# A change to a kernel

A Trainium2 kernel in raw Bass. Each change is traced through the code before it is run; then its result is given, and at the end why.

## The inputs

From the reference program:

~~~python
D_MODEL = 1024
BATCH = 1
SEQ = 1024
DEPTH = 1
GRID_W = 64
MIX_WIDTH = D_MODEL
NA_HEADS = 8
NA_HEAD_DIM = 64
NA_WIDTH = NA_HEADS * NA_HEAD_DIM
NA_WIN_R = 8
NA_WIN_C = 16
NA_QCB = 16
NA_KCB = 32
NA_NCB = GRID_W // NA_QCB
HG_HEADS = 4
HG_DK = 128
HG_DV = 128
HG_FDIM = HG_HEADS * HG_DK
HG_WIDTH = HG_HEADS * HG_DV
HG_CHUNK = 64
D_FF = 4 * D_MODEL
RMS_EPS = 1e-6
SPLIT_SIZES = (NA_WIDTH, NA_WIDTH, NA_WIDTH, HG_FDIM, HG_FDIM, HG_FDIM, HG_WIDTH, HG_WIDTH)
D_IN_PROJ = 3 * NA_WIDTH + 3 * HG_FDIM + 2 * HG_WIDTH
kernel_name = "hybrid_natten_hgrn2_encoder_block"
_drawn_inputs = setup_inputs
def setup_inputs(seed: int = 0) -> dict:
    key = jax.random.key(seed)
    ks = jax.random.split(key, 14)
    f32 = jnp.float32
    nrm = lambda k, shape, s: jax.random.normal(k, shape, f32) * s
    return {
        "x": jax.random.normal(ks[0], (BATCH, SEQ, D_MODEL), f32),
        "w_in": nrm(ks[1], (DEPTH, D_MODEL, D_IN_PROJ), D_MODEL ** -0.5),
        "w_out": nrm(ks[2], (DEPTH, MIX_WIDTH, D_MODEL), MIX_WIDTH ** -0.5),
        "attn_norm_w": 1.0 + nrm(ks[3], (DEPTH, D_MODEL), 0.02),
        "mlp_norm_w": 1.0 + nrm(ks[4], (DEPTH, D_MODEL), 0.02),
        "q_norm_w": 1.0 + nrm(ks[5], (DEPTH, NA_HEAD_DIM), 0.02),
        "k_norm_w": 1.0 + nrm(ks[6], (DEPTH, NA_HEAD_DIM), 0.02),
        "rpb": nrm(ks[7], (DEPTH, NA_HEADS, 2 * NA_WIN_R - 1, 2 * NA_WIN_C - 1), 0.02),
        "hg_norm_w": 1.0 + nrm(ks[8], (DEPTH, HG_DV), 0.02),
        "lb_fwd": 1.0 + nrm(ks[9], (DEPTH + 1, HG_FDIM), 0.1),
        "lb_bwd": 1.0 + nrm(ks[10], (DEPTH + 1, HG_FDIM), 0.1),
        "w_up": nrm(ks[11], (DEPTH, D_MODEL, D_FF), D_MODEL ** -0.5),
        "w_down": nrm(ks[12], (DEPTH, D_FF, D_MODEL), D_FF ** -0.5),
    }
def setup_inputs(seed=0):
    import zlib
    import numpy as np
    out = dict(_drawn_inputs(seed))
    spreads = {}
    factors = {'attn_norm_w': 3.204,
     'mlp_norm_w': 10.432,
     'q_norm_w': 8.0,
     'k_norm_w': 8.0,
     'rpb': 64.0,
     'hg_norm_w': 6.439}
    for name, (base, spread) in spreads.items():
        noise = np.random.default_rng([zlib.crc32(name.encode()), seed]).standard_normal(out[name].shape)
        drawn = base * np.exp(spread * noise) if base else spread * noise
        out[name] = __import__('jax').numpy.asarray(drawn.astype(out[name].dtype))
    for name, factor in factors.items():
        out[name] = (out[name] * factor).astype(out[name].dtype)
    return out
~~~

## The kernel

This version passes the check below. Parts that the changes do not touch are left out, as marked.

~~~python
from contextlib import ExitStack
import numpy as np
import concourse.bass as bass
from concourse import mybir
F32 = mybir.dt.float32
F32R = mybir.dt.float32r
U8 = mybir.dt.uint8
I32 = mybir.dt.int32
ALU = mybir.AluOpType
ACT = mybir.ActivationFunctionType
P = 128
D = 1024
S = 1024
KT = D // P
TT = S // P
HALF = 512
NA_HEADS, NA_DIM = 8, 64
PAIRS = NA_HEADS // 2
GRID = 64
NG, NB = 4, 4
BAND = 32
BAND_START = [0, 8, 24, 32]
# ... lines 23 to 44 left out
GATE_MIN = -41.0
RING, STAGE = 4, 2
# ... lines 47 to 56 left out
SET_BANK = (4, 5, 6, 7, 4, 5, 6, 7, 1, 5, 3, 7, 1, 5, 0, 1, 5, 0, 1, 5, 0, 1, 5, 0, 5, 0, 0, 1)
# ... lines 58 to 60 left out
UP_BANK = {1: 0, 2: 0, 6: 1, 7: 2, 4: 2, 5: 3, 3: 3}
# ... lines 62 to 66 left out
C_Q, C_K, C_V, C_HQ, C_FF, C_FB, C_HV, C_HG = [512 * i for i in range(8)]
M_HG, M_NA = 0, NHALF * P
M_END = M_NA + 3 * BIAS_ROWS * BAND
def shape_tables():
# ... lines 71 to 82 left out
    for k, n in enumerate([0, 1, 3]):
        first = np.clip(16 * n + c - 8, 0, GRID - 16) - BAND_START[n]
# ... lines 85 to 92 left out
def weight_tiles():
    order = [("in", C_V + P * c) for c in range(4)]
    for p in range(PAIRS):
        order += [("in", C_Q + P * p), ("in", C_K + P * p)]
    order += [("in", C_HV + P * c) for c in range(4)]
    for h in range(HG_HEADS):
        order += [("in", c + P * h) for c in (C_FF, C_FB, C_HQ)]
# ... lines 100 to 113 stand in the diff
    for h in range(HG_HEADS):
        u += [(k, h, i) for k in ("ff", "fb", "hq") for i in range(2)]
    u += [("hg", h, i) for h in range(HG_HEADS) for i in range(2)]
    return u
UNITS = proj_units()
# ... lines 119 to 125 stand in the diff
FIRST_HEAD = list(range(UNIT[("ff", 0, 0)], UNIT[("hq", 0, 1)] + 1))
PIECES = 10
_steps = [(u, k) for u in range(UNIT[("hq", 0, 1)] + 1, len(UNITS)) for k in range(KT)]
_totals = [6 * KT, 6 * KT, 7 * KT, 7 * KT]
_counts = [[n * (i + 1) // PIECES - n * i // PIECES for i in range(PIECES)] for n in _totals]
UNIT_STEPS = [[[_steps.pop(0) for _ in range(n)] for n in c] for c in _counts]
assert not _steps
HEAD_UNITS = [[[u for u, k in p if k == KT - 1] for p in head] for head in UNIT_STEPS]
BY_ACT = ("hv", "hq")
HEAD_PARTS = 2 * NHALF
def bank_uses(n, by_act):
    return sum((UNITS[i][0] in BY_ACT) == by_act for i in range(n + 1))
def hybrid_block(nc, x, w_in, w_out, attn_norm_w, mlp_norm_w, q_norm_w, k_norm_w, rpb, hg_norm_w,
                 lb_fwd, lb_bwd, w_up, w_down, tables, masks, out):
    ctx = ExitStack()
    with ctx:
        def sem(name):
            return ctx.enter_context(nc.semaphore(name))
# ... lines 144 to 148 left out
        uT_hi = place("uT_hi", [P, KT, S], F32R)
        uT_lo = place("uT_lo", [P, KT, S], F32R)
        w_hi = place("w_hi", [P, RING, 1024], F32R)
        w_lo = place("w_lo", [P, RING, 1024], F32R)
        stage = place("stage", [P, STAGE, 1024], F32)
        tab = place("tab", [P, 3 * P], F32)
        hg_mask = place("hg_mask", [P, NHALF, P], U8, 1)
        norm_w = place("norm_w", [P, 2, KT], F32)
# ... lines 157 to 168 left out
        one_col = place("one_col", [P, 1], F32)
        work = at[0]
        ident, head_mean, all_mean = tab[:, 0:P], tab[:, P:2 * P], tab[:, 2 * P:3 * P]
        q_tiles = place("q_tiles", [P, 2, 2, NG, NB, P], F32R)
# ... lines 173 to 178 left out
        pT_lo = place("pT_lo", [P, 2, 384], F32R)
        bias = place("bias", [P, BIAS_ROWS, BAND], F32)
        rpb_win = place("rpb_win", [P, 12 * RPB_PITCH], F32)
        na_mask = place("na_mask", [P, 3, BIAS_ROWS, BAND], U8, 1)
# ... lines 183 to 190 stand in the diff
        k_both = place("k_both", [P, S], F32)
        forget = place("forget", [P, 2 * S + 8], F32)
        at[0] = work + TT * 512 * 4 + 4 * S * 4
        near_keys = place("near_keys", [P, 3, S], F32)
        far_keys = place("far_keys", [P, 2, S], F32)
        h_gate = place("h_gate", [P, S], F32)
        tmp = place("tmp", [P, 2, HALF], F32)
        gate_t = place("gate_t", [P, HALF], F32)
# ... lines 199 to 204 left out
        BWD, FWD = 0, 1
# ... lines 206 to 258 left out
        first = int(nc.sbuf_base) + 31 & ~31
# ... lines 260 to 297 left out
        def acc_part(p, t):
            i, half = {0: (0, 0), 1: (1, 1), 2: (0, 1), 3: (0, 1), 4: (1, 1), 5: (0, 0), 6: (1, 0)}[p]
            return acc[i][:, t, HALF * half:HALF * half + HALF]
        A11, S1, S2, S4, S3, A12, A22, A21 = range(8)
        def act_part(j, i):
            return u_tok[:, TT - 1, HALF:D] if (j, i) == (1, A22) else abuf[:, i, :]
        na_back = nc.alloc_sbuf_tensor_at("na_back", [P, PAIRS, S], F32, offset=work + TT * 512 * 4)
        assert max(end_attention + 8192, end_hgrn, end_mlp) <= int(nc.sbuf_usable_end), (
            end_attention, end_hgrn, end_mlp, int(nc.sbuf_usable_end))
        bank = [ctx.enter_context(nc.psum_tensor(f"bank{i}", [P, HALF], F32)) for i in range(8)]
        v_dram = [nc.dram_tensor(f"v_dram{i}", [S, 512], F32).ap() for i in range(2)]
        na_dram = nc.dram_tensor("na_dram", [PAIRS * P, S], F32).ap()
        h_dram = nc.dram_tensor("h_dram", [S, D], F32).ap()
        a_dram = nc.dram_tensor("a_dram", [UPS * 7 * P, HALF], F32).ap()
        tab_load = sem("tab_load")
        norm_load = sem("norm_load")
# ... lines 314 to 319 stand in the diff
        dve_own = sem("dve_own")
        sq_done = sem("sq_done")
        u_ready = sem("u_ready")
        uT_done = sem("uT_done")
        uT_act = sem("uT_act")
        uT_dve = sem("uT_dve")
        proj_done = sem("proj_done")
        act_freed = sem("act_freed")
        dve_freed = sem("dve_freed")
        unit_act = sem("unit_act")
# ... lines 330 to 333 left out
        v_stored = [sem(f"v_stored{i}") for i in range(2)]
# ... lines 335 to 415 left out
        cleared = sem("cleared")
# ... lines 417 to 429 left out
        FIRST_QK = UNIT[("q", 0, 0)]
        heads = (slice(0, 64), slice(64, 128))
        def freed(n):
            by_act = UNITS[n][0] in BY_ACT
            return (act_freed if by_act else dve_freed), bank_uses(n, by_act)
# ... lines 435 to 438 left out
        def qk_count(n):
            return sum({"q": 4, "k": 1}[UNITS[i][0]] for i in range(FIRST_QK, n + 1))
# ... lines 441 to 449 left out
            eng.wait_ge(na_store, 16 * PAIRS)
            eng.wait_ge(pv_done, NG * STEPS)
        def out_bank(i, bank0):
# ... lines 453 to 458 stand in the diff
            return q_tiles[heads[h], p % 2, part, g, :, 64 * h:64 * h + 64].rearrange("p n (r c) -> p r n c", c=16)
        def q_source(g2, h):
            return qk_t[heads[h], 2, 256 * g2:256 * g2 + 256].rearrange("p (r n c) -> p r n c", n=NB, c=16)
# ... lines 462 to 467 left out
        def _(sp):
            x_v = x.rearrange("b (t p) d -> p (b t) d", p=P)
            def load_x(t):
                sp.dma_start(x_tok[:, t, :], x_v[:, t, :]).then_inc(x_load[t], 16)
            def load_parameters():
                with nc.allow_non_contiguous_dma(reason="small parameter vectors"):
# ... lines 474 to 477 left out
                    for i, src in enumerate((lb_fwd, lb_bwd)):
                        for r in range(2):
                            sp.dma_start(lb_raw[:, i, r, :], src[r].rearrange("(h d) -> d h", d=P)).then_inc(c_load, 16)
            w_in_v = w_in.rearrange("o (k p) n -> p (o k) n", p=P)
# ... lines 482 to 485 left out
            def load_bias_window(p):
                if p >= 1:
                    sp.wait_ge(bias_done, 9 * p)
                for h in range(2):
                    for r in range(4):
                        src = rpb[2 * p + h, :, 3 - r:15 - r, :].rearrange("c r v -> c (r v)")
                        sp.dma_start(rpb_win[64 * h + 16 * r:64 * h + 16 * r + 16, :], src).then_inc(rpb_load, 16)
            def load_band(s):
# ... lines 494 to 496 left out
                for i, dst in enumerate((v_hi, v_lo)):
                    for r in range(4):
                        src = v_dram[i].rearrange("(g r c) e -> r c g e", r=4, c=GRID)[
# ... lines 500 to 520 stand in the diff
                    if (s + 1) % NB == 0 and (s + 1) // NB < PAIRS:
                        load_bias_window((s + 1) // NB)
                    load_band(s)
                if n == N_IN + RING:
# ... lines 525 to 527 left out
                    sp.wait_ge(decayed, key_step(HG_HEADS - 1, 0))
                    sp.wait_ge(na_store, 16 * PAIRS)
                    sp.dma_start(na_back[:, :, :], na_dram.rearrange("(f p) s -> p f s", p=P)).then_inc(na_load, 16)
                if n == N_IN + RING + 1:
# ... lines 532 to 539 stand in the diff
                                 w_in_v[:, :, where:where + P]).then_inc(w_load[n % STAGE], 16)
                else:
                    sp.dma_start(dst, w_out_v[where]).then_inc(w_load[n % STAGE], 16)
            def load_up(j):
                for f in range(2):
                    if j == 0:
                        sp.wait_ge(w_split, 2 * (N_TILES - 1 + f))
# ... lines 547 to 551 left out
                    sp.dma_start(up_raw(j, f).rearrange("p (k c) -> p k c", k=KT),
# ... lines 553 to 622 left out
                for t in range(4):
                    sp.wait_ge(summed, 28 * (DOWNS - 1) + 4 * (5 + i) + t + 1)
                    sp.dma_start(out_v[4 * i + t], acc[i][:, t, :]).then_inc(out_store, 16)
            sp.wait_ge(h_store, 16 * TT)
# ... lines 627 to 634 stand in the diff
            def split(i, loaded, used, turn):
                pool.wait_ge(w_load[i % STAGE], loaded)
                if used is not None:
                    pool.wait_ge(w_used, used)
                pool.tensor_tensor(w_hi[:, i, :], stage[:, i % STAGE, :],
                                   one_col[:, 0:1].to_broadcast([P, 1024]), ALU.mult).then_inc(w_split, 1)
                pool.wait_ge(w_split, turn + 1)
# ... lines 642 to 657 stand in the diff
                else:
                    pool.wait_ge(proj_done, len(UNITS))
                    hi, lo = w_late[:, n % 2, 0, :], w_late[:, n % 2, 1, :]
                pool.tensor_tensor(hi, stage[:, n % STAGE, :], one_col[:, 0:1].to_broadcast([P, 1024]),
                                   ALU.mult).then_inc(w_split, 1)
                pool.wait_ge(w_split, 2 * n + 1)
                pool.tensor_tensor(lo, stage[:, n % STAGE, :], hi.bitcast(F32), ALU.subtract).then_inc(w_split, 1)
            def up_lo(n):
                pool.wait_ge(x_hi, n + 1)
                pool.tensor_tensor(ring_part(w_lo, n), up_operand(*UP_SEQ[n]), ring_part(w_hi, n).bitcast(F32), ALU.subtract).then_inc(x_lo, 1)
            def token_sums(t):
                pool.wait_ge(u_ready, TT + 4 + t + 1)
                pool.wait_ge(y_turned, 4)
                low, high = u_tok[:, t, 0:HALF], u_tok[:, 4 + t, 0:HALF]
                pool.tensor_tensor(low, high, low, ALU.subtract).then_inc(t13_sum, 1)
                pool.wait_ge(t13_sum, 2 * t + 1)
                pool.tensor_tensor(high, u_tok[:, 4 + t, HALF:D], high, ALU.subtract).then_inc(t13_sum, 1)
# ... lines 675 to 683 left out
            for m in range(SLOTS):
                pool.wait_ge(b_hi, m + 1)
                pool.tensor_tensor(split_of(m, 1), a_raw[:, m % 4, :, :], split_of(m, 0).bitcast(F32),
                                   ALU.subtract).then_inc(b_lo, 1)
        @block.scalar
        def _(act):
            own = [0]
            def step(ins):
                ins.then_inc(act_own, 1)
                own[0] += 1
# ... lines 694 to 700 stand in the diff
                step(act.activation(rstd[:, norm, t:t + 1], ssq[:, norm, t:t + 1], ACT.Ln,
# ... lines 702 to 712 stand in the diff
                cols = slice(part * HALF, part * HALF + HALF)
                if kind in ("v", "hv", "hq"):
                    act.wait_ge(proj_done, n + 1)
# ... lines 716 to 725 stand in the diff
                        act.wait_ge(score_done, NG * NB * (PAIRS - 1))
                    act.activation(h_v[:, part, 256 * what:256 * what + 256], b[:, 0:256], ACT.Copy).then_inc(act_freed, 1)
                elif kind == "hq":
                    if what:
                        act.wait_ge(q_ready, 2 * what)
                        act.wait_ge(*level_done(what - 1, 0, 1))
                    act.activation(h_q[:, cols], b[:, :], ACT.Copy).then_inc(act_freed, 1)
                elif kind in ("ff", "fb"):
                    d = {"ff": FWD, "fb": BWD}[kind]
                    act.wait_ge(*freed(n))
                    step(act.activation(gate_t[:, :], gate_t[:, :], ACT.Exp, scale=-1.0))
                    step(act.activation(gate_t[:, :], gate_t[:, :], ACT.Ln, bias=one_col[:, 0:1]))
                    step(act.activation(gate_t[:, :], gate_t[:, :], ACT.Exp, scale=-1.0))
                    if what >= 2:
                        act.wait_ge(kT_done, 4 * (what - 1))
                    if what:
                        act.wait_ge(*level_done(what - 1, 1, 1))
                        act.wait_ge(*queries_moved(what - 1, 0, 1))
                        act.wait_ge(far_moved, key_step(what - 1, 0))
                        act.wait_ge(decayed, key_step(what - 1, 0))
                    for odd in range(2):
                        dst = (far(what) if odd == (d == FWD) else near(0))[:, cols]
                        act.activation(dst[:, odd::2], gate_t[:, odd::2], ACT.Identity,
                                       scale=lb_neg[:, 1 - d, what:what + 1],
                                       bias=lb_rest[:, 1 - d, what:what + 1]).then_inc(unit_act, 1)
                    act.activation(forget_of(d)[:, cols], gate_t[:, :], ACT.Identity,
                                   scale=lb_rest[:, 1 - d, what:what + 1],
                                   bias=lb[:, 1 - d, what:what + 1]).then_inc(unit_act, 1)
# ... lines 754 to 769 left out
            def qk_hi(n):
                kind, p, part = UNITS[n]
# ... lines 772 to 874 left out
            def keep_p1(j):
# ... lines 876 to 878 left out
                act.activation(s1[:, j % 2, :], bank[4 * (j % 2)][:, :], ACT.Copy).then_inc(p1_kept, 1)
# ... lines 880 to 894 left out
            def down_weights(m):
# ... lines 896 to 902 left out
                act.activation(down_slot(w_hi, m), down_operand(m), ACT.Copy).then_inc(v_hi_done, 1)
            def down_acts(m):
                act.wait_ge(b_raw[m % 4], 16 * (m // 4 + 1))
                if m < 4:
                    act.wait_ge(up_used, UP_AT[(UPS - 1, 1 if m < 2 else 6)] + 1)
                else:
# ... lines 909 to 929 stand in the diff
                qk_square(n)
                qk_root(n)
                qk_hi(n)
            qk_square(BEFORE - 2)
            for s in range(-2, STEPS):
                qk = BEFORE + s if -2 <= s <= 9 else None
# ... lines 936 to 940 left out
                values = [UNIT[("hv", 0, 0)] + i for i in VALUE_UNITS.get(s, ())]
# ... lines 942 to 1059 left out
        def _(dve):
            own = [0]
            def step(ins):
                ins.then_inc(dve_own, 1)
                own[0] += 1
                dve.wait_ge(dve_own, own[0])
            def normalise_tokens(norm, t):
                dve.wait_ge(sq_done, TT * norm + t + 1)
                if norm == 0:
                    dve.tensor_scalar(x_tok[:, t, :], x_tok[:, t, :], rstd[:, 0, t:t + 1], None, ALU.mult).then_inc(u_ready, 1)
                else:
                    dve.wait_ge(row_load, 16)
                    dve.scalar_tensor_tensor(u_tok[:, t, :], resid[:, t, :], rstd[:, 1, t:t + 1], w_row[:, :],
                                             ALU.mult, ALU.mult).then_inc(u_ready, 1)
            def take_set(g):
                dve.wait_ge(y_hi, g + 1)
                if SETS[g // 4] == 3:
                    dve.wait_ge(h_store, 16 * TT)
# ... lines 1078 to 1093 stand in the diff
                if kind in ("ff", "fb", "hg"):
                    dve.wait_ge(proj_done, n + 1)
                    dve.wait_ge(unit_act, act_hands(n))
                    if UNITS[n - 1][0] == "hg":
                        dve.wait_ge(*freed(n - 1))
                    ins = dve.tensor_scalar(gate_t[:, :], bank[n % 2][:, :], GATE_MIN, None, ALU.max)
                    if kind == "hg":
                        ins.then_inc(unit_dve, 1)
                    else:
                        ins.then_inc(dve_freed, 1)
            def gated_part(h, part):
                n = 2 * h + part
                cols = slice(part * HALF, part * HALF + HALF)
                dve.wait_ge(o_norm, n + 1)
                dve.wait_ge(*freed(UNIT[("hg", h, part)]))
                y = mixer_tile(PAIRS + h)[:, 4 * part:4 * part + 4, :]
                dve.tensor_tensor(y, y, h_gate[:, cols].rearrange("p (c i) -> p c i", i=P), ALU.mult).then_inc(y_done, 1)
            def finish_gate(n):
                kind, what, part = UNITS[n]
                cols = slice(part * HALF, part * HALF + HALF)
                if kind == "hg":
                    dve.wait_ge(unit_act, act_hands(n) + 1)
                    if what:
                        dve.wait_ge(y_done, 2 * what - 1 + part)
                    dve.tensor_tensor(h_gate[:, cols], bank[n % 2][:, :], gate_t[:, :], ALU.mult).then_inc(dve_freed, 1)
                    if what < HG_HEADS - 1:
                        gated_part(what, part)
            def qk_product(n):
                c = "qk".index(UNITS[n][0])
                dve.wait_ge(unit_act, act_hands(n) + 1)
# ... lines 1124 to 1127 left out
            def qk_lo(n):
                kind, p, part = UNITS[n]
                dve.wait_ge(*freed(n))
                dve.wait_ge(unit_act, act_hands(n + 1))
                if kind == "k":
                    cols = slice(part * HALF, part * HALF + HALF)
# ... lines 1134 to 1226 left out
            def chain_states(h):
# ... lines 1228 to 1230 left out
                for d in range(2):
                    for j in range(2):
                        chunks = (((0, 1, 2, 3), (4, 5, 6)), ((7, 6, 5, 4), (3, 2, 1)))[d][j]
                        dve.wait_ge(upd_done, 4 * h + 2 * d + j + 1)
                        for k, c in enumerate(chunks):
                            src = bank[4 + 2 * d + j][:, P * k:P * k + P]
                            dst = state[:, d, c - d, :]
                            if c == (0, 7)[d]:
                                ins = dve.tensor_copy(dst, src)
                            else:
                                last = state[:, d, c - 1 if d == 0 else c, :]
                                ins = dve.scalar_tensor_tensor(dst, last, chunk_decay(1 - d, c), src, ALU.mult, ALU.add)
                            if k < len(chunks) - 1:
                                step(ins)
                        ins.then_inc(st_done, 1)
                        dve.wait_ge(st_done, 4 * h + 2 * d + j + 1)
            def head_result(h):
                for part in range(2):
# ... lines 1249 to 1251 left out
                    dve.scalar_tensor_tensor(y, bank[6 + part][:, :].rearrange("p (c i) -> p c i", i=P), gnorm[:, 0:1],
                                             tmp[:, part, :].rearrange("p (c i) -> p c i", i=P),
                                             ALU.mult, ALU.mult).then_inc(o_norm, 1)
            def mixer_lo(b):
                for f in range(FBLK):
                    k = FBLK * b + f
                    dve.wait_ge(m_hi, k + 1)
                    hi, lo, src = mixed[b][:, 0, f, :], mixed[b][:, 1, f, :], mixer_tile(k)
                    if b >= 2:
                        hi, lo = (a.rearrange("p (c i) -> p c i", i=P) for a in (hi, lo))
# ... lines 1262 to 1282 stand in the diff
            dve.wait_ge(lb_exp, 1)
            step(dve.tensor_scalar(lb[:, :, :], lb[:, :, :], BIG, 1.0, ALU.min, ALU.add))
            step(dve.reciprocal(lb[:, :, :], lb[:, :, :]))
            step(dve.tensor_scalar(lb_rest[:, :, :], lb[:, :, :], -1.0, 1.0, ALU.mult, ALU.add))
            step(dve.tensor_scalar(lb_neg[:, :, :], lb[:, :, :], 1.0, None, ALU.subtract))
            dve.tensor_scalar(qk_w[:, 0:1], qk_w[:, 0:1], -float(NA_DIM) ** -0.5, None, ALU.mult).then_inc(params, 1)
            dve.wait_ge(params, 1)
            for n in range(FIRST_QK, BEFORE - 2):
                qk_product(n)
                qk_lo(n)
            for s in range(-2, STEPS + 1):
                qk = BEFORE + s if -2 <= s <= 9 else None
# ... lines 1295 to 1496 left out
        def _(pe):
            def product(dst, a, b, first=True, last=True, skip=False):
                pe.matmul(dst, a[0], b[0], start=first, stop=False, skip_group_check=skip)
                pe.matmul(dst, a[0], b[1], start=False, stop=False, skip_group_check=skip)
# ... lines 1501 to 1515 stand in the diff
                if p in (1, 2):
                    pe.wait_ge(u_ready, TT + 4)
                elif p == 3:
                    pe.wait_ge(u_ready, TT + 8)
# ... lines 1520 to 1533 left out
                    pe.wait_ge(added, 48)
                for t in range(4):
                    at_ = col + P * k
                    ins = pe.transpose(bank[SET_BANK[g]][:, P * t:P * t + P], u_tok[:, t0 + t, at_:at_ + P], ident)
# ... lines 1538 to 1554 stand in the diff
                        w = [t[:, r:r + 2, P * k:P * k + P] for t in ring]
                        dst = b[:, 0:256]
                        first = pe.matmul(dst, a[0], w[0], start=k == 0, stop=False)
                        if k == 0 and done:
                            first.then_inc(w_used, done)
                        pe.matmul(dst, a[0], w[1], start=False, stop=False)
                        ins = pe.matmul(dst, a[1], w[0], start=False, stop=k == KT - 1)
# ... lines 1562 to 1568 stand in the diff
                        u = [t[:, k, part * HALF:part * HALF + HALF] for t in uT]
                        first = pe.matmul(b[:, :], w[0], u[0], start=k == 0, stop=False)
                        if k == 0 and done:
                            first.then_inc(w_used, done)
                        pe.matmul(b[:, :], w[0], u[1], start=False, stop=False)
                        ins = pe.matmul(b[:, :], w[1], u[0], start=False, stop=k == KT - 1)
                if ks[-1] == KT - 1:
                    ins.then_inc(proj_done, 1)
            def take_steps(steps):
                for n in sorted({n for n, _ in steps}):
                    projection(n, [k for m, k in steps if m == n])
            def qk_average(n):
                pe.wait_ge(qk_sq, n - FIRST_QK + 1)
                if n > FIRST_QK:
                    pe.wait_ge(unit_act, act_hands(n - 1) + 1)
                pe.matmul(bank[7][:, :], head_mean, qk_t[:, 0, :], start=True, stop=True).then_inc(qk_mean, 1)
            def score_tiles(s, groups):
# ... lines 1586 to 1589 left out
                for g in groups:
# ... lines 1591 to 1594 left out
                    cols = slice(BAND_START[n], BAND_START[n] + BAND)
# ... lines 1596 to 1598 left out
            def transpose_probs(s, kg):
# ... lines 1600 to 1603 left out
                for j, g in enumerate(KG_GROUPS[kg]):
                    at = TILE_OFF[g] + P * (kg - KG0[g])
                    ins = pe.transpose(bank[4 + i % 2][:, P * j:P * j + P], probs[:, s % 2, at:at + P], ident)
# ... lines 1607 to 1620 left out
            def level(h, i):
                for cg in range(2):
# ... lines 1623 to 1637 left out
                    for c in range(4 * cg, 4 * cg + 4):
# ... lines 1639 to 1642 left out
                        ins = pe.matmul(bank[2 + cg][:, P * (c % 4):P * (c % 4) + P], k, q, start=True, stop=True)
                    ins.then_inc(lev_done, 1)
            def chunk_products(h, share):
# ... lines 1646 to 1648 left out
                for d in range(2):
# ... lines 1650 to 1653 left out
                    else:
                        pe.wait_ge(mix_done, 2 * STEPS)
                        pe.wait_ge(unit_act, act_hands(UNIT[("hv", 0, 0)]))
                    for cg in range(2):
                        for c in range(4 * cg, 4 * cg + 4):
                            ins = pe.transpose(bank[4 + 2 * d + cg][:, P * (c % 4):P * (c % 4) + P],
                                               chunk((near(NHALF), far(h))[d], c), ident)
                        ins.then_inc(kT_done, 1)
                for d in range(2):
                    share(2 * d)
                    pe.wait_ge(kT_act, 4 * h + 2 * d + 2)
                    for j in range(2):
                        for k, c in enumerate((((0, 1, 2, 3), (4, 5, 6)), ((7, 6, 5, 4), (3, 2, 1)))[d][j]):
                            ins = pe.matmul(bank[4 + 2 * d + j][:, P * k:P * k + P], chunk(k_tok, c),
                                            h_v[:, c, P * h:P * h + P], start=True, stop=True)
                        ins.then_inc(upd_done, 1)
                    share(2 * d + 1)
            def head_outputs(h):
# ... lines 1672 to 1674 left out
                for part in range(2):
                    for c in range(4 * part, 4 * part + 4):
                        dst = bank[6 + part][:, P * (c % 4):P * (c % 4) + P]
                        pe.matmul(dst, h_v[:, c, P * h:P * h + P], scores[:, c, :], start=True, stop=False)
                        if c >= 1:
                            ins = pe.matmul(dst, state[:, 0, c - 1, :], chunk(query_of(FWD), c), start=False, stop=c == 7)
                        if c <= 6:
                            ins = pe.matmul(dst, state[:, 1, c, :], chunk(query_of(BWD), c), start=False, stop=True)
                    ins.then_inc(o_done, 1)
            def head_means(h):
                for part in range(2):
# ... lines 1686 to 1697 stand in the diff
                projection(n, range(2, KT))
            for s in range(-2, STEPS):
                def share(i):
                    if s in STEP_UNIT:
                        projection(STEP_UNIT[s], range(2 * i, 2 * i + 2))
                    for j in VALUE_UNITS.get(s, ())[i:i + 1]:
                        projection(UNIT[("hv", 0, 0)] + j)
# ... lines 1705 to 1708 left out
                if -2 <= s <= 9:
                    qk_average(BEFORE + s)
# ... lines 1711 to 1741 left out
            def add_product(i, blocks, finished, free):
                t, half = divmod(i, 2)
# ... lines 1744 to 1849 left out
~~~

## The check

Each version is built for the chip and then run in the instruction-level simulator with its race detector on. The run must end, and the outputs must be finite and agree with the reference within bounds. A version can fail by a data race, a semaphore race, a deadlock, NaN or inf, wrong values, a read of memory that it has not written, or a refusal by the build. The simulator fills memory that was never written with NaN and refuses most reads of bytes that still belong to an earlier tile.

## Change 1, to the kernel above

~~~diff
--- before.py
+++ after.py
@@ -100,14 +100,13 @@
     order += [("in", C_HG + P * h) for h in range(HG_HEADS)]
     order += [("out", k) for k in range(KT)]
     return order
-UT_AFTER = {1: (8, 9, 10, 11), 2: (12, 13, 14, 15)}
-UT_SPREAD = {(0, 3): (8, 9, 10, 11), (1, 1): (12, 13, 14, 15)}
-UT_TAKEN = [(8, 9, 10, 11), (12, 13, 14, 15), (), ()]
+V_LOADS = ((0, 1), (1, 2), (2, 4), (4, 6), (6, 8))
+T_PAIRS = TT // 2
 TILES = weight_tiles()
 N_IN = 32
 N_TILES = len(TILES)
 def proj_units():
-    u = [("v", c, t) for c in range(2) for t in range(TT)]
+    u = [("v", 0, t) for t in range(TT)]
     for p in range(PAIRS):
         u += [("q", p, 0), ("q", p, 1), ("k", p, 0), ("k", p, 1)]
     u += [("hv", c, t) for c in range(2) for t in range(TT)]
@@ -119,7 +118,7 @@
 UNIT = {u: n for n, u in enumerate(UNITS)}
 TILE_OF = {("in", c): n for n, (k, c) in enumerate(TILES) if k == "in"}
 COL = {"q": C_Q, "k": C_K, "ff": C_FF, "fb": C_FB, "hq": C_HQ, "hg": C_HG}
-BEFORE = 16 + 6
+BEFORE = TT + 6
 STEP_UNIT = {s: BEFORE + 1 + s for s in range(-2, 9)}
 VALUE_UNITS = {10: (0, 1, 2), 11: (3, 4, 5), 12: (6, 7, 8), 13: (9, 10, 11), 14: (12, 13), 15: (14, 15)}
 BANDS_BEFORE = {14: (2, 3, 4), 15: (5, 6), 16: (7, 8), 17: (9, 10, 11), 18: (12, 13, 14), 19: (15,)}
@@ -183,8 +182,10 @@
         qk_t = place("qk_t", [P, 3, HALF], F32)
         mix_na = place("mix_na", [P, S], F32)
         end_attention = at[0]
-        vs = nc.alloc_sbuf_tensor_at("vs", [P, 2, 2, 256], F32, offset=end_attention)
+        vs = nc.alloc_sbuf_tensor_at("vs", [P, 2, 2, HALF], F32, offset=end_attention)
         x_tok = nc.alloc_sbuf_tensor_at("x_tok", [P, TT, D], F32, offset=work)
+        raw_v = nc.alloc_sbuf_tensor_at("raw_v", [P, 4, HALF], F32, offset=work + TT * D * 4)
+        sq_scratch = nc.alloc_sbuf_tensor_at("sq_scratch", [P, D], F32, offset=work + TT * D * 4 + 8192)
         at[0] = work
         h_v = place("h_v", [P, TT, 512], F32)
         h_q = place("h_q", [P, S], F32)
@@ -314,6 +315,9 @@
         c_load = sem("c_load")
         x_load = [sem(f"x_load{t}") for t in range(TT)]
         w_load = [sem(f"w_load{i}") for i in range(STAGE)]
+        v_w_load = [sem(f"v_w_load{i}") for i in range(len(V_LOADS))]
+        v_w_hi = sem("v_w_hi")
+        v_w_first = sem("v_w_first")
         w_split = sem("w_split")
         w_used = sem("w_used")
         act_own = sem("act_own")
@@ -453,6 +457,14 @@
             return bank[bank0 + (i + 2) % 4]
         def uT_bank(n):
             return bank[4 + n % 4]
+        def v_weight(t, k):
+            return t[:, k // 2, HALF * (k % 2):HALF * (k % 2) + HALF]
+        def v_raw_weight(k):
+            return v_weight(stage, k) if k < 4 else raw_v[:, k - 4, :]
+        def v_bank(t):
+            return bank[t % 4]
+        def turned(g, k):
+            return bank[4 + k // 2][:, 256 * (k % 2):256 * (k % 2) + 256]
         def mixer_tile(k):
             return na_back[:, k, :] if k < PAIRS else h_v[:, :, P * (k - PAIRS):P * (k - PAIRS) + P]
         def q_place(part, p, g, h):
@@ -500,21 +512,31 @@
                             r, BAND_START[n]:BAND_START[n] + BAND, :, P * p:P * p + P]
                         sp.dma_start(dst[32 * r:32 * r + 32, s % 2, :, :].bitcast(F32), src).then_inc(v_load[s % 2], 16)
             w_up_v = w_up.rearrange("o (k p) n -> p (o k) n", p=P)
-            for t in range(4):
+            def load_v_weights(i):
+                a, b = V_LOADS[i]
+                dst = stage[:, :, :].rearrange("p s (k c) -> p (s k) c", c=HALF)[:, a:b, :] if b <= 4 else raw_v[:, a - 4:b - 4, :]
+                sp.dma_start(dst, w_in_v[:, a:b, C_V:C_V + HALF]).then_inc(v_w_load[i], 16)
+            load_x(0)
+            load_v_weights(0)
+            sp.dma_start(tab[:, :], tables).then_inc(tab_load, 16)
+            load_x(1)
+            load_v_weights(1)
+            load_v_weights(2)
+            load_v_weights(3)
+            load_x(2)
+            load_x(3)
+            load_v_weights(4)
+            for t in range(4, TT):
                 load_x(t)
-            sp.dma_start(tab[:, :], tables).then_inc(tab_load, 16)
             for n, (kind, where) in enumerate(TILES):
-                if n == 2:
-                    with nc.allow_non_contiguous_dma(reason="small parameter vector"):
-                        sp.dma_start(norm_w[:, 0, :], attn_norm_w.rearrange("o (k p) -> p (o k)", p=P)).then_inc(norm_load, 16)
-                    for t in range(4, TT):
-                        load_x(t)
+                if n < 4:
+                    continue
                 if n == 4:
                     load_parameters()
                     load_bias_window(0)
                 if n == 10:
                     for i in range(2):
-                        sp.wait_ge(v_stored[i], 32 * 8)
+                        sp.wait_ge(v_stored[i], 32 * 4)
                     load_band(0)
                     load_band(1)
                 for s in BANDS_BEFORE.get(n, ()):
@@ -532,8 +554,7 @@
                     sp.wait_ge(o_done, 2 * HG_HEADS)
                     for t in range(TT):
                         sp.dma_start(resid[:, t, :], x_v[:, t, :]).then_inc(resid_load[t], 16)
-                if n >= STAGE:
-                    sp.wait_ge(w_split, 2 * (n - STAGE + 1))
+                sp.wait_ge(w_split, 2 * (n - 3) if n < 6 else 2 * (n - STAGE + 1))
                 dst = stage[:, n % STAGE, :]
                 if kind == "in":
                     sp.dma_start(dst.rearrange("p (k c) -> p k c", k=KT),
@@ -627,8 +648,8 @@
             for i in range(7):
                 sp.wait_ge(a_store[i], 16 * UPS)
             sp.wait_ge(out_store, 16 * TT)
-            sp.wait_ge(v_stored[0], 32 * 8)
-            sp.wait_ge(v_stored[1], 32 * 8)
+            sp.wait_ge(v_stored[0], 32 * 4)
+            sp.wait_ge(v_stored[1], 32 * 4)
             sp.wait_ge(na_store, 16 * PAIRS)
         @block.gpsimd
         def _(pool):
@@ -642,16 +663,23 @@
                 pool.tensor_tensor(w_lo[:, i, :], stage[:, i % STAGE, :], w_hi[:, i, :].bitcast(F32),
                                    ALU.subtract).then_inc(w_split, 1)
             pool.wait_ge(ready_cols, 2)
-            for i in range(RING):
-                split(i, 16 * (i // STAGE + 1), None, 2 * i)
+            for k in range(KT):
+                hi = v_weight(w_hi, k)
+                if k == 0:
+                    pool.wait_ge(v_w_load[0], 16)
+                    pool.tensor_tensor(hi, v_raw_weight(k), one_col[:, 0:1].to_broadcast([P, HALF]), ALU.mult).then_inc(v_w_first, 1)
+                    pool.wait_ge(v_w_first, 1)
+                else:
+                    pool.wait_ge(v_w_hi, k)
+                pool.tensor_tensor(v_weight(w_lo, k), v_raw_weight(k), hi.bitcast(F32), ALU.subtract).then_inc(w_split, 1)
             def split_turns(first, end):
                 with pool.Fori(first, end, 1) as r:
                     for i in range(RING):
-                        split(i, r * (16 * RING // STAGE) + 16 * (i // STAGE + 1),
+                        split(i, r * (16 * RING // STAGE) + 16 * (i // STAGE + 1) - 32,
                               r * RING + (i + 1 - RING), r * (2 * RING) + 2 * i)
             split_turns(1, N_TILES // RING - 1)
             for n in range(N_TILES - 4, N_TILES):
-                pool.wait_ge(w_load[n % STAGE], 16 * (n // STAGE + 1))
+                pool.wait_ge(w_load[n % STAGE], 16 * (n // STAGE - 1))
                 if n < N_TILES - 2:
                     pool.wait_ge(w_used, n + 1 - RING)
                     hi, lo = w_hi[:, n % RING, :], w_lo[:, n % RING, :]
@@ -694,7 +722,7 @@
                 act.wait_ge(act_own, own[0])
             def rms(norm, t):
                 if norm == 0:
-                    src, scratch = x_tok, vs[:, :, :, :].rearrange("p a b c -> p (a b c)")
+                    src, scratch = x_tok, sq_scratch[:, :]
                 else:
                     src, scratch = resid, u_tok[:, t, :]
                 step(act.activation(scratch, src[:, t, :], ACT.Square, accum_out=ssq[:, norm, t:t + 1]))
@@ -702,11 +730,13 @@
                                     scale=1.0 / D, bias=eps_col[:, 0:1]))
                 act.activation(rstd[:, norm, t:t + 1], rstd[:, norm, t:t + 1], ACT.Exp,
                                scale=-0.5).then_inc(sq_done, 1)
-            def take_uT(norm, n):
-                k, half = n % KT, n // KT
-                act.wait_ge(uT_done, norm * 16 + n + 1)
-                act.activation(uT_hi[:, k, half * HALF:half * HALF + HALF], uT_bank(n)[:, :], ACT.Copy,
-                               scale=norm_w[:, norm, k:k + 1]).then_inc(uT_act, 1)
+            def take_uT(g, k):
+                act.wait_ge(uT_done, 4 * g + k // 2 + 1)
+                act.activation(uT_hi[:, k, 256 * g:256 * g + 256], turned(g, k), ACT.Copy,
+                               scale=norm_w[:, 0, k:k + 1]).then_inc(uT_act, 1)
+            def v_weights(k):
+                act.wait_ge(v_w_load[next(i for i, (a, b) in enumerate(V_LOADS) if a <= k < b)], 16)
+                act.activation(v_weight(w_hi, k), v_raw_weight(k), ACT.Copy).then_inc(v_w_hi, 1)
             def unit(n):
                 kind, what, part = UNITS[n]
                 b = bank[n % 2]
@@ -716,10 +746,10 @@
                 if kind == "v":
                     if n >= 2:
                         act.wait_ge(v_stored[n % 2], 32 * (n // 2))
-                    act.activation(vs[:, n % 2, 0, :].bitcast(F32R), b[:, 0:256], ACT.Copy).then_inc(unit_act, 1)
+                    act.activation(vs[:, n % 2, 0, :].bitcast(F32R), v_bank(n)[:, :], ACT.Copy).then_inc(unit_act, 1)
                     act.wait_ge(*freed(n))
                     for i in range(2):
-                        act.dma_start(v_dram[i][P * part:P * part + P, 256 * what:256 * what + 256],
+                        act.dma_start(v_dram[i][P * part:P * part + P, :],
                                       vs[:, n % 2, i, :]).then_inc(v_stored[n % 2], 16)
                 elif kind == "hv":
                     if (what, part) == (0, 0):
@@ -909,21 +939,33 @@
                     act.wait_ge(down_used, m - 3)
                 act.activation(split_of(m, 0), a_raw[:, m % 4, :, :], ACT.Copy).then_inc(b_hi, 1)
             act.preload_act_table_set("natural_log_exp_and_others")
+            with nc.allow_non_contiguous_dma(reason="small parameter vector"):
+                act.dma_start(norm_w[:, 0, :], attn_norm_w.rearrange("o (k p) -> p (o k)", p=P)).then_inc(norm_load, 16)
             act.wait_ge(ready_cols, 2)
-            for t in range(TT):
-                if t == 4:
-                    act.wait_ge(norm_load, 16)
-                    for n in range(KT):
-                        take_uT(0, n)
+            for t in range(2):
                 act.wait_ge(x_load[t], 16)
                 rms(0, t)
+            v_weights(1)
+            act.wait_ge(norm_load, 16)
+            for k in range(KT):
+                take_uT(0, k)
+                if k % 2:
+                    v_weights(2 + k // 2)
+            v_weights(6)
+            v_weights(7)
+            for g in range(1, T_PAIRS):
+                for t in (2 * g, 2 * g + 1):
+                    act.wait_ge(x_load[t], 16)
+                    rms(0, t)
+                for k in range(KT):
+                    take_uT(g, k)
+                unit(2 * g - 2)
+                unit(2 * g - 1)
             for dst, a, b in ((na_mask[:, :, :, :].rearrange("p s r c -> p (s r c)"), M_NA, M_END),
                               (hg_mask[:, :, :].rearrange("p l i -> p (l i)"), M_HG, M_NA)):
                 act.dma_start(dst.bitcast(I32), masks[:, a // 4:b // 4]).then_inc(mask_load, 16)
-            for n in range(FIRST_QK):
-                unit(n)
-                for i in UT_AFTER.get(n, ()):
-                    take_uT(0, i)
+            unit(TT - 2)
+            unit(TT - 1)
             act.wait_ge(lb_diff, 1)
             act.activation(lb[:, :, :], lb[:, :, :], ACT.Exp).then_inc(lb_exp, 1)
             for n in range(FIRST_QK, BEFORE - 2):
@@ -1078,16 +1120,14 @@
                 p, k = SETS[g // 4], g % 4
                 dve.tensor_tensor(set_part(p, 1, k), bank[SET_BANK[g]][:, :], set_part(p, 0, k).bitcast(F32),
                                   ALU.subtract).then_inc(y_lo, 1)
-            def take_uT(norm, n):
-                k, half = n % KT, n // KT
-                dve.wait_ge(uT_act, 16 * norm + n + 1)
-                cols = slice(half * HALF, half * HALF + HALF)
-                dve.scalar_tensor_tensor(uT_lo[:, k, cols], uT_bank(n)[:, :], norm_w[:, norm, k:k + 1],
+            def take_uT(g, k):
+                dve.wait_ge(uT_act, KT * g + k + 1)
+                cols = slice(256 * g, 256 * g + 256)
+                dve.scalar_tensor_tensor(uT_lo[:, k, cols], turned(g, k), norm_w[:, 0, k:k + 1],
                                          uT_hi[:, k, cols].bitcast(F32), ALU.mult, ALU.subtract).then_inc(uT_dve, 1)
             def value_lo(n):
-                b = bank[n % 2]
                 dve.wait_ge(unit_act, act_hands(n) + 1)
-                dve.tensor_tensor(vs[:, n % 2, 1, :].bitcast(F32R), b[:, 0:256], vs[:, n % 2, 0, :],
+                dve.tensor_tensor(vs[:, n % 2, 1, :].bitcast(F32R), v_bank(n)[:, :], vs[:, n % 2, 0, :],
                                   ALU.subtract).then_inc(dve_freed, 1)
             def clamp_gate(n):
                 kind = UNITS[n][0]
@@ -1262,21 +1302,21 @@
                     dve.tensor_tensor(lo, src, hi.bitcast(F32), ALU.subtract).then_inc(m_lo, 1)
             dve.memset(eps_col[:, :], EPS).then_inc(ready_cols, 1)
             dve.memset(one_col[:, :], 1.0).then_inc(ready_cols, 1)
-            for t in range(TT):
-                if t == 4:
+            for g in range(T_PAIRS):
+                for t in (2 * g, 2 * g + 1):
+                    normalise_tokens(0, t)
+                if g == 0:
                     dve.wait_ge(norm_load, 16)
-                    for n in range(KT):
-                        take_uT(0, n)
-                normalise_tokens(0, t)
-            for n in range(FIRST_QK):
-                value_lo(n)
-                for i in UT_AFTER.get(n, ()):
-                    take_uT(0, i)
-                if n == 6:
-                    dve.wait_ge(uT_done, 16)
-                    dve.memset(q_tiles[:, 0, :, :, :, :].bitcast(F32), 0.0).then_inc(cleared, 1)
-                if n == 8:
-                    dve.memset(q_tiles[:, 1, :, :, :, :].bitcast(F32), 0.0).then_inc(cleared, 1)
+                for k in range(KT):
+                    take_uT(g, k)
+                if g:
+                    value_lo(2 * g - 2)
+                    value_lo(2 * g - 1)
+            dve.wait_ge(uT_done, 16)
+            dve.memset(q_tiles[:, 0, :, :, :, :].bitcast(F32), 0.0).then_inc(cleared, 1)
+            value_lo(TT - 2)
+            value_lo(TT - 1)
+            dve.memset(q_tiles[:, 1, :, :, :, :].bitcast(F32), 0.0).then_inc(cleared, 1)
             dve.wait_ge(mask_load, 32)
             dve.wait_ge(c_load, CONSTS)
             dve.tensor_tensor(lb[:, :, :], lb_raw[:, :, 1, :], lb_raw[:, :, 0, :], ALU.subtract).then_inc(lb_diff, 1)
@@ -1501,15 +1541,34 @@
                 return pe.matmul(dst, a[1], b[0], start=False, stop=last, skip_group_check=skip)
             ring = (w_hi, w_lo)
             uT = (uT_hi, uT_lo)
-            def transpose_tokens(n):
-                k, half = n % KT, n // KT
-                b = uT_bank(n)
-                if n >= 4:
-                    pe.wait_ge(uT_dve, n - 3)
-                pe.wait_ge(u_ready, 4 * half + 4)
-                for t in range(4):
-                    ins = pe.transpose(b[:, P * t:P * t + P], x_tok[:, 4 * half + t, P * k:P * k + P], ident)
-                ins.then_inc(uT_done, 1)
+            def transpose_tokens(g):
+                for t in range(2):
+                    pe.wait_ge(u_ready, 2 * g + t + 1)
+                    for k in range(KT):
+                        if g and t == 0 and k % 2 == 0:
+                            pe.wait_ge(uT_dve, KT * (g - 1) + k + 2)
+                        ins = pe.transpose(turned(g, k)[:, P * t:P * t + P], x_tok[:, 2 * g + t, P * k:P * k + P], ident)
+                        if t and k % 2:
+                            ins.then_inc(uT_done, 1)
+            def value_pair(g):
+                for t in (2 * g, 2 * g + 1):
+                    if t >= 4:
+                        pe.wait_ge(*freed(t - 4))
+                for k in range(KT):
+                    pe.wait_ge(w_split, k + 1)
+                    pe.wait_ge(uT_dve, KT * g + k + 1)
+                    for t in (2 * g, 2 * g + 1):
+                        a = [x_[:, k, P * t:P * t + P] for x_ in uT]
+                        w = [v_weight(x_, k) for x_ in ring]
+                        first = pe.matmul(v_bank(t)[:, :], a[0], w[0], start=k == 0, stop=False)
+                        if (g, t % 2) == (T_PAIRS - 1, 0) and k in (2, 4, 6):
+                            first.then_inc(w_used, 1)
+                        pe.matmul(v_bank(t)[:, :], a[0], w[1], start=False, stop=False)
+                        ins = pe.matmul(v_bank(t)[:, :], a[1], w[0], start=False, stop=k == KT - 1)
+                        if k == KT - 1:
+                            ins.then_inc(proj_done, 1)
+                    if k == (6 if g == 0 else 5) and g + 1 < T_PAIRS:
+                        transpose_tokens(g + 1)
             def turn_set(g):
                 p, k = SETS[g // 4], g % 4
                 t0, col = {1: (0, 0), 2: (0, HALF), 7: (4, 0), 5: (0, 0), 3: (4, HALF), 6: (0, 0), 4: (0, HALF)}[p]
@@ -1538,17 +1597,19 @@
                 ins.then_inc(y_turned, 1)
             def projection(n, ks=range(KT)):
                 kind, what, part = UNITS[n]
-                if n >= 2 and ks[0] == 0:
-                    pe.wait_ge(*freed(n - 2))
+                if ks[0] == 0:
+                    pe.wait_ge(*freed(n - 4 if n < TT + 2 else n - 2))
                 b = bank[n % 2]
                 done = 0
-                if n:
-                    k1, _, p1 = UNITS[n - 1]
-                    done = 2 * (p1 == TT - 1) if k1 in ("v", "hv") else int(p1 == 1)
-                if kind in ("v", "hv"):
-                    tile = TILE_OF[("in", (C_V if kind == "v" else C_HV) + 256 * what)]
+                k1, _, p1 = UNITS[n - 1]
+                if k1 == "hv":
+                    done = 2 * (p1 == TT - 1)
+                else:
+                    done = int(k1 == "v" or p1 == 1)
+                if kind == "hv":
+                    tile = TILE_OF[("in", C_HV + 256 * what)]
                     pe.wait_ge(w_split, 2 * (tile + 2))
-                    pe.wait_ge(uT_dve, 8 if part < 4 else 16)
+                    pe.wait_ge(uT_dve, 32)
                     r = tile % RING
                     for k in ks:
                         a = [t[:, k, P * part:P * part + P] for t in uT]
@@ -1562,7 +1623,7 @@
                 else:
                     tile = TILE_OF[("in", COL[kind] + P * what)]
                     pe.wait_ge(w_split, 2 * (tile + 1))
-                    pe.wait_ge(uT_dve, 16)
+                    pe.wait_ge(uT_dve, 32)
                     r = tile % RING
                     for k in ks:
                         w = [t[:, r, P * k:P * k + P] for t in ring]
@@ -1686,12 +1747,10 @@
                     pe.wait_ge(o_sq, 2 * h + part + 1)
                     pe.matmul(bank[4 + part][:, :], all_mean, tmp[:, part, :], start=True, stop=True).then_inc(o_mean, 1)
             pe.wait_ge(tab_load, 16)
-            for n in range(KT):
-                transpose_tokens(n)
-            for n in range(FIRST_QK + 1):
-                projection(n)
-                for i in UT_AFTER.get(n, ()):
-                    transpose_tokens(i)
+            transpose_tokens(0)
+            for g in range(T_PAIRS):
+                value_pair(g)
+            projection(FIRST_QK)
             for n in range(FIRST_QK + 1, BEFORE - 1):
                 projection(n, range(2))
                 qk_average(n - 1)
~~~

### Trace

1. Hunks in order.
- Constants: V becomes one 512-column pass (8 units). BEFORE goes from 22 to 14.
- Memory: `vs` doubles to 8192 B. `raw_v` and `sq_scratch` are new, behind `x_tok`.
- Semaphores: `v_w_load[5]`, `v_w_hi`, `v_w_first` are new.
- Helpers: V weights lie across all four ring slots, V results in banks 0-3, turned tokens in half-banks of 4-7.
- SP: new load order, tiles 0-3 skipped, `v_stored` targets 128.
- Pool: eight half-slot splits, `w_load` targets two loads lower.
- ACT, DVE: turning by token pair, values interleaved.
- PE: `transpose_tokens(g)`, `value_pair(g)`, new `freed`, `w_used` and `uT_dve` counts.

2. Weight places. `v_weight` maps k=0..7 to slots 0,0,1,1,2,2,3,3, halves 0 and 512. For k<4 the raw data is in `stage`, for k=4..7 in `raw_v[:, k-4]`. V_LOADS (0,1),(1,2),(2,4) fill stage and (4,6),(6,8) fill raw_v 0:2 and 2:4. Each load has its own semaphore, and `a <= k < b` picks the right one.

3. Split chain. Pool does hi for k=0 and waits `v_w_first`. For k≥1 it waits `v_w_hi >= k`. ACT calls v_weights in order 1; 2,3,4,5 after odd turns; then 6,7, so the value k means weight k is rounded. w_split ends at 8, equal to four old tiles times two.

4. Is stage overwritten too soon? Tile 4 waits w_split 2 (k=0,1 done, both in stage slot 0). Tile 5 waits 4 (k=2,3). Tile 6 waits 2*(6-2+1)=10, tile 4's split. Each lo follows its hi, so ACT's reads are covered too.

5. w_load. Tile 4 brings w_load[0] to 16. Pool at r=1,i=0 waits 32+16-32=16, and at i=2 32. The tail `16*(n//STAGE-1)` gives 16 for n=4 by the same rule. The counts agree.

6. w_used. Pool wants 1,2,3,4 for tiles 4..7. PE increments at t=6 on k=2,4,6. By then t=7 with the preceding k has been issued, and matmuls complete in program order. The fourth comes from `projection(8)`, where k1 is "v". Tile 4 needs only the first, so no cycle arises. Slot 3 is released only after all of k=6,7.

7. Turning. Group g increments uT_done on t=1, k=1,3,5,7, so ACT's `4*g + k//2 + 1` holds, and 16 is the total. Before group g+1 writes bank 4+k/2, PE waits `KT*(g-1)+k+2` in its own g: both halves have been read by DVE, which itself waits for ACT. The PE write against readers is closed by bank.

8. Can ACT and DVE meet in one bank? DVE reads turned(g,0) after uT_act 8g+1. ACT goes straight on to turned(g,1), the other half of bank 4, with nothing waiting for DVE. The Trainium skill's PSUM page says that even two reads of different engines on one bank and quadrant collide on silicon. The bytes are disjoint and both are reads, so no value dependency is violated. Whether the simulator's detector reports read against read is not settled by the printed lines. This stays an open risk.

9. Half-bank transposes. Each sets its own start, and clearing bits keeps data. Nothing accumulates there, so t=0's result survives t=1's.

10. Order of the pairs. PE transposes group 0, then value_pair(0) reaches k=6 and transposes group 1, needing u_ready 4. DVE normalises 2,3 after take_uT(0,*), and ACT reaches rms(2) after v_weights(7), which needs only loads. PE then finishes k=7, proj_done 1,2. ACT unit(0),(1) follow take_uT(1,*), and DVE value_lo(0),(1) match. value_pair(1) at k=5 transposes group 2; its u_ready 5 needs value_lo(1), already fed. value_pair(2) waits freed(0),(1). value_pair(3) waits freed(2),(3), supplied in the g=2 rounds. No cycle.

11. V banks. t uses t%4, and t≥4 waits freed(t-4). FIRST_QK is 8: n=8 takes bank 0 and waits freed(4); n=9 takes bank 1 and waits freed(5); n=10 returns to freed(8). bank_uses counts v under dve, in DVE order. Bank 7's qk_average comes after projection(8) has waited uT_dve 32 = 4*8, so all turned reads are finished.

12. Values. `vs` is 2*2*512*4 = 8192 B, exactly what the assertion reserves. unit(n) waits `32*(n//2)` on its parity; 4 units times 32 give 128, SP's new target at tile 10 and at the end. DVE's lo write follows ACT's increment, which is after the same store wait.

13. Overlays. q_tiles takes 2*2*4*4*128*4 = 32768 B, just x_tok's span. DVE clears part 0 after uT_done 16 and part 1 later. raw_v and sq_scratch take the following 12288 B, under lines left out. `rpb_win` is loaded at n=4 with no wait before it, but q_tiles is followed by the hidden places, pT_lo (3072) and bias before it. The band buffers that SP fills wait for all V stores, by when raw_v and the scratch are dead. The exact offset of rpb_win cannot be formed.

14. Parameters. norm_w comes by ACT's queue; ACT and DVE both wait norm_load 16. sq_scratch is written only by Square, with a step wait each time. x_tok normalisation follows sq_done, after that read. Operands are legal: 512 moving columns, one PSUM input per DVE operation.

15. Parity. V units fall from 16 to 8, both even, so `n % 2` banks stay aligned for all later units. STEP_UNIT moves with BEFORE. act_hands is left out; one increment per v unit is unchanged.

16. Weighing. The counts close and no wait cycle appears. The riskiest new access is ACT and DVE reading two halves of one bank at once. Against PE writes the line `pe.wait_ge(uT_dve, KT * (g - 1) + k + 2)` closes it; read against read remains open. Next is rpb_win's unseen place. The forecast is a pass, with a bank conflict as the main alternative.

Verdict before the run: it passes the check (chance of passing: 70 in 100).

### Result

The version failed with a data race.

~~~text
PsumBankConflict: PSUM bank conflict (core 0): DVE READ(bank4) and the earlier Activation READ(bank4) both use PSUM bank 4, partitions 0-31, and nothing orders them: the earlier instruction is Activation instruction #10 and engine DVE is only synchronized with Activation instructions through #9.
Prior Instruction I-1432 : ACT Activation wait:S[uT_done]>=1 out=[dt.float32r@uT_hi_49_set+1024:[[8192, 128], [1, 256]]] in=[dt.float32@bank4_set+256:[[512, 128], [1, 256]], 0, dt.float32@norm_w_56_set+1:[[16, 128], [1, 1]], 0] func=ActivationFunctionType.Copy  update:S[uT_act]++1
Current Instruction I-3821 : DVE TensorScalarPtr wait:S[uT_act]>=1 out=[dt.float32r@uT_lo_50_set:[[8192, 128], [1, 256]]] in=[dt.float32@bank4_set:[[512, 128], [1, 256]], dt.float32@norm_w_56_set:[[16, 128], [1, 1]], dt.float32@uT_hi_49_set:[[8192, 128], [1, 256]]] op0=AluOpType.mult reverse0=False op1=AluOpType.subtract reverse1=False apply_transpose=False is_tensor_scalar_addr=False is_scalar_tensor_tensor=True is_tensor_tensor_scan=False negate_second_output=False  update:S[uT_dve]++1
~~~

## Trying a fix

Step 8 of the trace found this fault and left it as a risk. Activation instruction #10 is `take_uT(0, 1)` in bank4 from column 256; DVE's read is `take_uT(0, 0)`, released by uT_act >= 1. DVE must wait until both halves of the bank have been taken.

~~~diff
--- before.py
+++ after.py
@@ -1122,5 +1122,5 @@
                                   ALU.subtract).then_inc(y_lo, 1)
             def take_uT(g, k):
-                dve.wait_ge(uT_act, KT * g + k + 1)
+                dve.wait_ge(uT_act, KT * g + 2 * (k // 2) + 2)
                 cols = slice(256 * g, 256 * g + 256)
                 dve.scalar_tensor_tensor(uT_lo[:, k, cols], turned(g, k), norm_w[:, 0, k:k + 1],
~~~

DVE now starts on a bank only after ACT has read both halves, and ACT returns to it only after PE's next turn, which already waits for both DVE reads. ACT's two reads share one `uT_done` target and need nothing from DVE in between, so no wait cycle arises. The V banks hold one unit each and cannot show the same slip. What weighs against a pass is a hidden overlay or count, such as `rpb_win`'s place, that this early stop may have masked. Chance of passing: 76 in 100.

The patched version passed the check.

The run confirms that the new `uT_act` target orders the two reads and brings no deadlock; nothing was run on a chip. The patch cures the fault: the target rises by one for even k and stays for odd k. DVE's even turn can no longer overlap ACT's odd turn in one bank, which is the overlap that the rule forbids. ACT could instead wait `uT_dve` at `KT * g + k` before odd k. A V bank holds one unit at a time, and its second unit waits `freed(t - 4)`.

## Why change 1 failed

The rule comes from the message and the Trainium skill's PSUM page: two engines must not access one bank and quadrant together, reads included, even on disjoint columns.

In the passing kernel each turn filled a whole `uT_bank(n)`, so ACT's next turn lay in another bank. The next turn in that bank waited `uT_dve` at `n - 3`.

On silicon the results would be at risk wherever the two reads overlap in time: that page reports error 1004 and mostly wrong data for colliding reads. Not run on a chip.

The trace in hindsight. Step 8 named the exact place and cited the page that calls this a collision. It then left it as "Whether the simulator's detector reports read against read is not settled", and step 16 forecast a pass. What was assumed is that disjoint bytes and two reads might be tolerated. The cited page includes reads against reads, and the run showed that the check does too, so the two `take_uT` bodies with `4 + k // 2` decided the case.

Step 16's forecast is therefore false. Step 7 recounts correctly, but its wait does not order ACT against DVE within one group. It still serves the patched version, where it keeps ACT's next read of a bank behind DVE's last. The counts in steps 3 to 6 and 10 to 12 hold on a recount.

The `rpb_win` placement raised in step 13 is not touched by the patch, and the patched version passed the simulator with it.

To carry over. When a change packs two tiles into the same quadrants of one PSUM bank and two engines read them in turn, check that the reads of different engines are ordered: either the second engine waits until the first has read both tiles, or the first engine's read of the second tile waits for the other's read of the first. Disjoint columns and read-only access do not excuse a missing wait.
